# A change to a kernel

A Trainium2 kernel in Tile for eight cores. Each change is traced through the code before it is run; then its result is given, and at the end why.

## The reference

~~~python
import jax
import jax.numpy as jnp
from jax import lax
import numpy as np
D_MODEL = 1024
BATCH = 1
SEQ = 512
DEPTH = 1
CHUNK = 64
Q_BLOCK = 128
EPS = 1e-6
H_M = 4
W_M = D_MODEL // 2
DH_M = W_M // H_M
CONV_K = 4
H_F = 8
W_F = D_MODEL // 2
DH_F = W_F // H_F
D_FF = (8 * D_MODEL + 3 * 256 - 1) // (3 * 256) * 256
IN_SIZES = (W_M, W_M, W_M, W_M, H_M, H_M, W_F, W_F, W_F, H_F, D_MODEL, D_MODEL)
N_IN = sum(IN_SIZES)
MF_OFF = 4 * W_M + H_M
FF_OFF = 4 * W_M + 2 * H_M + 3 * W_F
kernel_name = "hybrid_mlstm_fox_block"
def rmsnorm(x, g):
    xf = x.astype(jnp.float32)
    y = xf * lax.rsqrt(jnp.mean(xf * xf, axis=-1, keepdims=True) + EPS)
    return (y * g.astype(jnp.float32)).astype(x.dtype)
def split_heads(t, n_heads):
    b, s, _ = t.shape
    return t.reshape(b, s, n_heads, -1).transpose(0, 2, 1, 3)
def merge_heads(t):
    b, h, s, d = t.shape
    return t.transpose(0, 2, 1, 3).reshape(b, s, h * d)
def causal_depthwise_conv(u, w, b):
    y = lax.conv_general_dilated(
        u, w[:, None, :].astype(u.dtype), window_strides=(1,),
        padding=[(CONV_K - 1, 0)], dimension_numbers=("NWC", "WIO", "NWC"),
        feature_group_count=u.shape[-1])
    return y + b.astype(u.dtype)
def mlstm_chunkwise(q, k, v, log_i, log_f):
    bsz, nh, s, d = q.shape
    nc = s // CHUNK
    def to_chunks(t):
        t = t.reshape(bsz, nh, nc, CHUNK, *t.shape[3:])
        return jnp.moveaxis(t, 2, 0)
    causal = jnp.tril(jnp.ones((CHUNK, CHUNK), dtype=bool))
    def step(carry, inp):
        c_mat, n_vec, m_prev = carry
        qc, kc, vc, ic, fc = inp
        b = jnp.cumsum(fc, axis=-1)
        log_d = jnp.where(causal, b[..., :, None] - b[..., None, :] + ic[..., None, :], -jnp.inf)
        m_inter = b + m_prev[..., None]
        m_t = jnp.maximum(m_inter, jnp.max(log_d, axis=-1))
        a = jnp.exp(m_inter - m_t)
        s_qk = jnp.einsum("bhtd,bhsd->bhts", qc, kc) * jnp.exp(log_d - m_t[..., None])
        num = a[..., None] * jnp.einsum("bhtk,bhkv->bhtv", qc, c_mat) + jnp.einsum("bhts,bhsv->bhtv", s_qk, vc)
        den = a * jnp.einsum("bhtk,bhk->bht", qc, n_vec) + jnp.sum(s_qk, axis=-1)
        h = num / jnp.maximum(jnp.abs(den), jnp.exp(-m_t))[..., None]
        b_last = b[..., -1]
        log_w = b_last[..., None] - b + ic
        m_new = jnp.maximum(b_last + m_prev, jnp.max(log_w, axis=-1))
        decay = jnp.exp(b_last + m_prev - m_new)
        w = jnp.exp(log_w - m_new[..., None])
        c_new = decay[..., None, None] * c_mat + jnp.einsum("bhs,bhsk,bhsv->bhkv", w, kc, vc)
        n_new = decay[..., None] * n_vec + jnp.einsum("bhs,bhsk->bhk", w, kc)
        return (c_new, n_new, m_new), h
    init = (jnp.zeros((bsz, nh, d, d), jnp.float32),
            jnp.zeros((bsz, nh, d), jnp.float32),
            jnp.zeros((bsz, nh), jnp.float32))
    _, hs = lax.scan(step, init, (to_chunks(q), to_chunks(k), to_chunks(v),
                                  to_chunks(log_i), to_chunks(log_f)))
    return jnp.moveaxis(hs, 0, 2).reshape(bsz, nh, s, d)
def forgetting_attention(q, k, v, log_f):
    s = q.shape[2]
    scale = q.shape[-1] ** -0.5
    cum = jnp.cumsum(log_f, axis=-1)
    outs = []
    for blk in range(s // Q_BLOCK):
        lo = blk * Q_BLOCK
        hi = lo + Q_BLOCK
        logits = (jnp.einsum("bhtd,bhsd->bhts", q[:, :, lo:hi], k[:, :, :hi]) * scale
                  + (cum[:, :, lo:hi, None] - cum[:, :, None, :hi]))
        mask = (lo + jnp.arange(Q_BLOCK))[:, None] >= jnp.arange(hi)[None, :]
        p = jax.nn.softmax(jnp.where(mask, logits, -jnp.inf), axis=-1)
        outs.append(jnp.einsum("bhts,bhsd->bhtd", p, v[:, :, :hi]))
    return jnp.concatenate(outs, axis=2)
def swiglu(h, w_gate, w_up, w_down):
    return (jax.nn.silu(h @ w_gate) * (h @ w_up)) @ w_down
def setup_float32(seed: int = 0) -> dict:
    key = jax.random.key(0)
    ks = jax.random.split(key, 16)
    def dense(k, shape, fan_in):
        return jax.random.normal(k, shape, jnp.float32) * fan_in ** -0.5
    def gain(k, shape):
        return 1.0 + 0.02 * jax.random.normal(k, shape, jnp.float32)
    x = jax.random.normal(ks[0], (BATCH, SEQ, D_MODEL), jnp.float32)
    norm1_g = gain(ks[1], (DEPTH, D_MODEL))
    w_in = dense(ks[2], (DEPTH, D_MODEL, N_IN), D_MODEL)
    b_in = 0.02 * jax.random.normal(ks[3], (DEPTH, N_IN), jnp.float32)
    b_in = b_in.at[:, MF_OFF:MF_OFF + H_M].add(jnp.linspace(3.0, 6.0, H_M))
    b_in = b_in.at[:, FF_OFF:FF_OFF + H_F].add(jnp.linspace(2.0, 6.0, H_F))
    conv_w = dense(ks[4], (DEPTH, CONV_K, 2 * W_M), CONV_K)
    conv_b = 0.02 * jax.random.normal(ks[5], (DEPTH, 2 * W_M), jnp.float32)
    mlstm_norm_g = gain(ks[6], (DEPTH, W_M))
    w_br_mlstm = dense(ks[7], (DEPTH, W_M, D_MODEL), W_M)
    w_br_fox = dense(ks[8], (DEPTH, W_F, D_MODEL), W_F)
    w_out = dense(ks[9], (DEPTH, D_MODEL, D_MODEL), D_MODEL)
    norm2_g = gain(ks[10], (DEPTH, D_MODEL))
    w_gate = dense(ks[11], (DEPTH, D_MODEL, D_FF), D_MODEL)
    w_up = dense(ks[12], (DEPTH, D_MODEL, D_FF), D_MODEL)
    w_down = dense(ks[13], (DEPTH, D_FF, D_MODEL), D_FF)
    norm_f_g = gain(ks[14], (D_MODEL,))
    return {"x": x, "norm1_g": norm1_g, "w_in": w_in, "b_in": b_in,
            "conv_w": conv_w, "conv_b": conv_b, "mlstm_norm_g": mlstm_norm_g,
            "w_br_mlstm": w_br_mlstm, "w_br_fox": w_br_fox, "w_out": w_out,
            "norm2_g": norm2_g, "w_gate": w_gate, "w_up": w_up, "w_down": w_down,
            "norm_f_g": norm_f_g}
def reference_float32(x, norm1_g, w_in, b_in, conv_w, conv_b, mlstm_norm_g, w_br_mlstm,
              w_br_fox, w_out, norm2_g, w_gate, w_up, w_down, norm_f_g):
    f32 = jnp.float32
    split_points = np.cumsum(IN_SIZES)[:-1].tolist()
    for l in range(DEPTH):
        h = rmsnorm(x, norm1_g[l])
        z = h @ w_in[l] + b_in[l]
        mq, mk, mv, mo, mi, mf, fq, fk, fv, ff, gm, gf = jnp.split(z, split_points, axis=-1)
        qk = jax.nn.silu(causal_depthwise_conv(jnp.concatenate([mq, mk], axis=-1), conv_w[l], conv_b[l]))
        mq, mk = qk[..., :W_M], qk[..., W_M:]
        hm = mlstm_chunkwise(
            split_heads(mq, H_M).astype(f32),
            split_heads(mk, H_M).astype(f32) * DH_M ** -0.5,
            split_heads(mv, H_M).astype(f32),
            mi.astype(f32).transpose(0, 2, 1),
            jax.nn.log_sigmoid(mf.astype(f32)).transpose(0, 2, 1))
        hm = hm * lax.rsqrt(jnp.mean(hm * hm, axis=-1, keepdims=True) + EPS)
        y_m = (merge_heads(hm) * mlstm_norm_g[l].astype(f32)
               * jax.nn.sigmoid(mo.astype(f32))).astype(x.dtype)
        hf = forgetting_attention(
            split_heads(fq, H_F).astype(f32),
            split_heads(fk, H_F).astype(f32),
            split_heads(fv, H_F).astype(f32),
            jax.nn.log_sigmoid(ff.astype(f32)).transpose(0, 2, 1))
        y_f = merge_heads(hf).astype(x.dtype)
        mix = jax.nn.sigmoid(gm) * (y_m @ w_br_mlstm[l]) + jax.nn.sigmoid(gf) * (y_f @ w_br_fox[l])
        x = x + mix @ w_out[l]
        x = x + swiglu(rmsnorm(x, norm2_g[l]), w_gate[l], w_up[l], w_down[l])
    return rmsnorm(x, norm_f_g)
_drawn_inputs = setup_float32
def setup_float32(seed=0):
    import zlib
    import numpy as np
    out = dict(_drawn_inputs(seed))
    spreads = {}
    factors = {'norm1_g': 4.34,
     'conv_b': 52.859,
     'mlstm_norm_g': 8.0,
     'norm2_g': 4.102,
     'norm_f_g': 8.235}
    for name, (base, spread) in spreads.items():
        noise = np.random.default_rng([zlib.crc32(name.encode()), seed]).standard_normal(out[name].shape)
        drawn = base * np.exp(spread * noise) if base else spread * noise
        out[name] = jnp.asarray(drawn.astype(out[name].dtype))
    for name, factor in factors.items():
        out[name] = (out[name] * factor).astype(out[name].dtype)
    return out
def setup_inputs():
    return {k: jnp.asarray(v).astype(jnp.bfloat16) for k, v in setup_float32(0).items()}
def reference(**inputs):
    out = reference_float32(**{k: v.astype(jnp.float32) for k, v in inputs.items()})
    return jax.tree.map(lambda v: v.astype(jnp.bfloat16), out)
~~~

## The kernel

This version passes the check below. Parts that the changes do not touch are left out, as marked.

~~~python
from contextlib import ExitStack
from concourse import mybir
import concourse.bass as bass
A = mybir.ActivationFunctionType
OP = mybir.AluOpType
AX = mybir.AxisListType
BF = mybir.dt.bfloat16
F32 = mybir.dt.float32
EPS = 1e-6
NEG = -1e30
def input_shard_spec():
    return {
        "w_gate": (None, None, ("core_a", "core_b", "hbm")),
        "w_up": (None, None, ("core_a", "core_b", "hbm")),
        "w_down": (None, ("core_a", "core_b", "hbm"), None),
    }
def kernel(tc, ins, outs):
    nc = tc.nc
    out = outs[0]
    x = ins["x"]
    V, S, P, T = nc.vector, nc.scalar, nc.gpsimd, nc.tensor
    ds = bass.ds
    with tc.sbuf_pool(name="sb", bufs=1) as pool, tc.psum_pool(name="ps", bufs=6) as pp, ExitStack() as stack, \
            tc.manual_schedule(engines={mybir.EngineType.PE, mybir.EngineType.Activation, mybir.EngineType.DVE, mybir.EngineType.Pool}):
        def sb(shape, dt, name):
            return pool.tile(shape, dt, name=name)
        def bank(name, dt=F32, tag="b"):
            return pp.tile([128, 512 if dt == F32 else 1024], dt, name=name, tag=tag, bufs=6 if tag == "b" else 1)
        NLE, SILU, EXPS = "natural_log_exp_and_others", "silu_and_others", "exp_and_others"
# ... lines 30 to 56 left out
        nrm2 = sb([8, 128], BF, "nrm2")
# ... lines 58 to 63 left out
        xres = sb([64, 1024], BF, "xres")
# ... lines 65 to 74 left out
        wga = sb([128, 8, 352], BF, "wga")
        wup = sb([128, 8, 352], BF, "wup")
# ... lines 77 to 87 left out
        wz = sb([128, 512], BF, "wz")
        V.memset(wz[:], 0.0)
        dum = bank("dum", tag="d")
        def warm(n):
            for _ in range(n):
                T.matmul(dum[:], lhsT=wz[:, 0:128], rhs=wz[:], start=True, stop=True)
        ident = sb([128, 128], BF, "ident")
        P.affine_select(ident[:], wz[:, 0:128], pattern=[[-1, 128]], compare_op=OP.not_equal, fill=1.0, base=0, channel_multiplier=1)
        epsc = sb([128, 1], F32, "epsc")
        V.memset(epsc[:], EPS)
        onesf = sb([128, 1], F32, "onesf")
        V.memset(onesf[:], 1.0)
        ones = sb([128, 512], BF, "ones")
        V.memset(ones[:], 1.0)
        onesb = ones[0:1, 0:128]
# ... lines 103 to 106 left out
        qa = sb([128, 512], BF, "qa")
        ka = sb([128, 512], BF, "ka")
# ... lines 109 to 114 left out
        maskT = sb([128, 128], BF, "maskT")
# ... lines 116 to 118 left out
        vf = sb([128, 4, 65], BF, "vf")
        vm = sb([128, 4, 129], BF, "vm")
# ... lines 121 to 125 left out
        gtr = [sb([128, 8, 64], BF, "gtf"), sb([128, 8, 64], BF, "gtm")]
        h2a = [sb([128, 2, 8, 64], BF, f"h2a{p_}") for p_ in range(4)]
        rsa = sb([128, 8, 64], F32, "rsa")
# ... lines 129 to 135 left out
        nsem = [0]
        def exchange(dst, src, **kw):
            s_ = sem[nsem[0]]
            nsem[0] += 1
            inc = cc.remote_dma_broadcast_einops(dst, src, remote_sem=s_, **kw)
            cc.wait_inc(s_, inc, acquire=[dst])
        def exchange_y(n, src):
            tp = bank(f"yp{n}", BF)
            for i in range(4):
                T.transpose(tp[0:64, i * 128:(i + 1) * 128], src[:, i, :], ident[:])
            V.tensor_copy(yT[n][:], tp[0:64, 0:512])
            exchange(yr[n][:], yT[n][:], rearrange="R (j a) (S t) -> S (R a) j t", sizes=dict(a=16, t=64))
# ... lines 148 to 150 left out
        for nme, off, n in (("mi", pidp // 2 + 2048, 1), ("mf", pidp // 2 + 2052, 1), ("ff", pidp + 3592, 1),
                            ("fq", pidp * 64 + 2056, 64), ("fk", pidp * 64 + 2568, 64),
                            ("mq", (pidp // 2) * 128, 128), ("mk", (pidp // 2) * 128 + 512, 128),
                            ("fv", pidp * 64 + 3080, 64), ("mv", (pidp // 2) * 128 + 1024, 128), ("mo", pidp * 64 + 1536, 64),
                            ("gm", pidp * 128 + 3600, 128), ("gf", pidp * 128 + 4624, 128)):
            if nme == "fv":
                cv = sb([4, 2, 128], BF, "cv")
                cbr = sb([1, 2, 128], BF, "cbr")
                for qk in range(2):
                    P.tensor_copy(cv[:, qk, :], cvw[:, ds((pidp // 2) * 128 + 512 * qk, 128)])
                    P.tensor_copy(cbr[:, qk, :], cvb[:, ds((pidp // 2) * 128 + 512 * qk, 128)])
            P.tensor_copy(brow[0:1, o:o + n], ball[0:1, ds(off, n)])
            seg[nme] = o
            o += n
        misc = bank("misc", tag="g")
        warm(3)
        T.matmul(misc[:, 0:8], lhsT=nrm[:], rhs=ident[0:8, 0:8], start=True, stop=True)
        g1 = sb([128, 8], F32, "g1")
        V.tensor_copy(g1[:], misc[:, 0:8])
# ... lines 170 to 172 left out
        gpv = misc[:, 16:28].rearrange("p (b c) -> p b c", c=3)
        def gate_cols(i):
            for k in range(8):
                T.matmul(gpv[:, i, :], lhsT=hT[:, k, i * 128:(i + 1) * 128], rhs=wg3[:, k, :], start=(k == 0), stop=(k == 7))
        zf = bank("zf")
        def zf_part(h):
            for k in range(8):
                T.matmul(zf[:, h * 256:(h + 1) * 256], lhsT=wfqk[:, k, :], rhs=hT[:, k, h * 256:(h + 1) * 256], start=(h == 0 and k == 0), stop=False)
# ... lines 181 to 194 left out
        rs = sb([128, 4], F32, "rs")
# ... lines 196 to 213 left out
        rbp = bank("rbp")
        def rs_rows():
            for i in range(4):
                for h_, part_ in enumerate((rsh, rsl)):
                    T.matmul(rbp[:, i * 128:(i + 1) * 128], lhsT=part_[:, i:i + 1].broadcast_to([128, 128]), rhs=ident[:], start=(h_ == 0), stop=(h_ == 1))
        def bias_cols():
            for qk in range(2):
                T.matmul(misc[:, 40 + 4 * qk:44 + 4 * qk], lhsT=cv[:, qk, :], rhs=ident[0:4, 0:4], start=True, stop=True)
                T.matmul(misc[:, 52 + qk:53 + qk], lhsT=cbr[0:1, qk, :], rhs=onesb[0:1, 0:1], start=True, stop=True)
            for j, nme in enumerate(("mq", "mk", "gf", "gm")):
                T.matmul(misc[:, 48 + j:49 + j], lhsT=brow[0:1, seg[nme]:seg[nme] + 128], rhs=onesb[0:1, 0:1], start=True, stop=True)
# ... lines 225 to 243 left out
        V.tensor_sub(lsp[:, 1, :], lsf, lsp[:, 0, :])
        def proj(dst, w, nme=None, mid=None):
            for k in range(8):
                T.matmul(dst[:], lhsT=w[:, k, :], rhs=hT[:, k, :], start=(k == 0), stop=(k == 7 and nme is None))
                if mid and k in mid:
                    mid[k]()
            if nme:
                T.matmul(dst[:], lhsT=brow[0:1, seg[nme]:seg[nme] + 128], rhs=ivr[0:1, :], start=False, stop=True)
        cp = misc[:, 32:40]
        def cumsum():
            for h_ in range(2):
                T.matmul(cp[:, 0:8], lhsT=tri[:], rhs=lsp[:, h_, :], start=(h_ == 0), stop=False)
            for h_ in range(2):
                for c in (2, 4, 6):
                    T.matmul(cp[:, c:8], lhsT=ones[:, 0:128], rhs=lsp[:, h_, 0:8 - c], start=False, stop=(h_ == 1 and c == 6))
# ... lines 259 to 264 left out
        rows = bank("rows")
        def splits():
            for i in range(4):
                T.matmul(splp[64:67, i * 128:(i + 1) * 128], lhsT=spl[:, i, :], rhs=ident[:], start=True, stop=True)
            for i in range(4):
                T.matmul(rows[0:1, i * 128:(i + 1) * 128], lhsT=spn[:, i:i + 1], rhs=ident[:], start=True, stop=True)
        def zq(k0, k1):
            for k in range(k0, k1):
                T.matmul(zp0[:], lhsT=wmq[:, k, :], rhs=hT[:, k, :], start=(k == 0), stop=(k == 7))
# ... lines 274 to 284 left out
        V.scalar_tensor_tensor(rem[:], cum[:, :, 1], -1.0, spl[:, :, 0], OP.mult, OP.subtract)
        V.tensor_copy(spl[:, :, 1], rem[:])
        V.tensor_sub(spl[:, :, 2], rem[:], spl[:, :, 1])
        zq(2, 7)
        splits()
        zq(7, 8)
        bias_cols()
        V.scalar_tensor_tensor(qa[0:64, :], zf[0:64, :], 0.125, rsb[0:64, :], OP.mult, OP.mult)
        V.tensor_tensor(ka[0:64, :], zf[64:128, :], rsb[64:128, :], OP.mult)
        cols = sb([128, 14], F32, "cols")
        S.activation(cols[:], misc[:, 40:54], A.Copy)
        diag = sb([128, 8, 128], BF, "diag")
        sw = sb([128, 2, 3], F32, "sw")
        cb = sb([128, 2], F32, "cb")
        gb2 = sb([128, 2], F32, "gb2")
        tv = cols[:, 0:8].rearrange("p (q j) -> p q j", q=2)
        for j in range(4):
            P.tensor_scalar(diag[:, j, :], ident[:], cols[:, j:j + 1], None, OP.mult)
        P.tensor_tensor(sw[:, :, 0:2], tv[:, :, 0:2], tv[:, :, 2:4], OP.add)
        P.tensor_tensor(sw[:, :, 2:3], sw[:, :, 0:1], sw[:, :, 1:2], OP.add)
# ... lines 305 to 312 left out
        nM = sb([1, 512], BF, "nM")
        V.tensor_tensor_scan(nM[:], zrow[:], rows[0:1, :], 0.0, OP.min, OP.min)
        V.tensor_tensor(uq[:, 0, 3:515], zp0[:], rsb[:], OP.mult)
        u = sb([128, 4], F32, "u")
        V.tensor_scalar(u[:], nu[:], -1.0, None, OP.mult)
        zp1 = bank("zp1")
        s1 = [bank("s1a"), bank("s1b"), bank("s1c")]
        reg = {3: (0, 0), 2: (1, 0), 0: (1, 384), 1: (2, 0)}
        nm = sb([128, 4], BF, "nm")
        def scores():
            for i in (3, 1, 2, 0):
                b, c = reg[i]
                n = 128 * (i + 1)
                T.matmul(s1[b][:, c:c + n], lhsT=qa[0:67, i * 128:(i + 1) * 128], rhs=ka[0:67, 0:n], start=True, stop=False)
                T.matmul(s1[b][:, c + n - 128:c + n], lhsT=ident[:], rhs=maskN[:], start=False, stop=True)
# ... lines 328 to 332 left out
        qkT = sb([128, 2, 512], BF, "qkT")
        for qk in range(2):
            cvp = bank(f"cvp{qk}")
            for j in range(4):
                T.matmul(cvp[:], lhsT=diag[:, 4 * qk + j, :], rhs=uq[:, qk, j:j + 512], start=(j == 0), stop=(j == 3))
            S.activation(qkT[:, qk, :], cvp[:], A.Silu, bias=cb[:, qk:qk + 1])
        S.preload_act_table_set(EXPS)
        bdm = sb([128, 4, 128], BF, "bdm")
        P.affine_select(bdm[:], wz[:].rearrange("p (b t) -> p b t", b=4), pattern=[[-1, 4], [0, 128]], compare_op=OP.not_equal, fill=1.0, base=-96, channel_multiplier=1)
        pair = sb([128, 128], F32, "pair")
        P.memset(pair[:], 0.0)
        for d in range(-96, 97, 32):
            P.affine_select(pair[:], pair[:], pattern=[[-1, 128]], compare_op=OP.not_equal, fill=1.0, base=d, channel_multiplier=1)
        selu = sb([128, 2, 32], BF, "selu")
        P.memset(selu[:], 0.0)
        for r in range(8):
            P.affine_select(selu[:], selu[:], pattern=[[1, 2], [-1, 32]], compare_op=OP.not_equal, fill=1.0, base=-32 * r, channel_multiplier=2)
        tho = sb([128, 4, 64], BF, "tho")
        rsh5 = sb([128, 4], F32, "rsh5")
        P.tensor_scalar(rsh5[:], rs[:], 0.5, None, OP.mult)
        def vproj(b):
            vp = bank(f"vp{b}")
            vpv = vp[:].rearrange("p (b c) -> p b c", b=2)
            for i in range(2):
                for k in range(8):
                    T.matmul(vpv[:, i, :], lhsT=hT[:, k, (2 * b + i) * 128:(2 * b + i + 1) * 128], rhs=wvo[:, k, :], start=(k == 0), stop=False)
                T.matmul(vpv[:, i, :], lhsT=ivr[0:1, (2 * b + i) * 128:(2 * b + i + 1) * 128], rhs=brow[0:1, seg["fv"]:seg["fv"] + 256], start=False, stop=True)
            return vpv
        def vevac(b, vpv):
            rb = rs[:, 2 * b:2 * b + 2].unsqueeze(2)
            V.tensor_tensor(vf[:, 2 * b:2 * b + 2, 0:64], vpv[:, :, 0:64], rb.broadcast_to([128, 2, 64]), OP.mult)
            V.tensor_tensor(vm[:, 2 * b:2 * b + 2, 0:128], vpv[:, :, 64:192], rb.broadcast_to([128, 2, 128]), OP.mult)
            for i in range(2):
                S.activation(tho[:, 2 * b + i, :], vpv[:, i, 192:256], A.Tanh, scale=rsh5[:, 2 * b + i:2 * b + i + 1])
        mcp = misc[:, 54:58]
        for i in range(4):
            T.matmul(mcp[:, i:i + 1], lhsT=nM[0:1, i * 128:(i + 1) * 128], rhs=onesb[0:1, 0:1], start=True, stop=True)
        vp0 = vproj(0)
        nmp = misc[96:100, 64:192]
        T.matmul(nmp, lhsT=nm[:], rhs=ident[:], start=True, stop=True)
        V.tensor_tensor(qa[96:100, :].rearrange("p (b t) -> p b t", b=4), nmp.unsqueeze(1).broadcast_to([4, 4, 128]), bdm[96:100], OP.mult)
        reg2 = {0: (0, 0), 1: (1, 0), 3: (1, 384), 2: (2, 0)}
        es = sb([128, 3, 512], BF, "es")
        ebs = [bank("e0"), bank("e1"), bank("e2")]
        for bb, js in ((0, (0,)), (1, (1, 3)), (2, (2,))):
            for j in js:
                c = reg2[j][1]
                n = 512 - 128 * j
                T.matmul(ebs[bb][:, c:c + n], lhsT=onesb, rhs=nM[0:1, j * 128:512], start=True, stop=False)
                T.matmul(ebs[bb][:, c:c + 128], lhsT=ident[:], rhs=maskT[:], start=False, stop=True)
            for j in js:
                c = reg2[j][1]
                n = 512 - 128 * j
                S.activation(es[:, bb, c:c + n], ebs[bb][:, c:c + n], A.Exp, bias=u[:, j:j + 1])
        em = sb([128, 4], F32, "em")
        V.tensor_tensor(em[:], mcp, cum[:, :, 0], OP.subtract)
        V.tensor_scalar(em[:], em[:], 40.0, None, OP.min)
        S.activation(em[:], em[:], A.Exp)
        s2 = [bank("s2a"), bank("s2b"), bank("s2c")]
        pt = sb([128, 3, 512], BF, "pt")
        for j in (0, 1, 3, 2):
            bb, c = reg2[j]
            n = 512 - 128 * j
            T.matmul(s2[bb][:, c:c + n], lhsT=ka[0:100, j * 128:(j + 1) * 128], rhs=qa[0:100, j * 128:512], start=True, stop=False)
            T.matmul(s2[bb][:, c:c + 128], lhsT=ident[:], rhs=maskT[:], start=False, stop=True)
        vevac(0, vp0)
        S.activation(pt[:, 0, :], s2[0][:], A.Exp)
        S.activation(pt[:, 1, :], s2[1][:], A.Exp)
        S.activation(pt[:, 2, 0:256], s2[2][:, 0:256], A.Exp)
        wt = sb([128, 3, 512], BF, "wt")
        sms = [bank("sm0"), bank("sm1"), bank("sm2")]
        for bb, js in ((0, (0,)), (1, (1, 3)), (2, (2,))):
            for j in js:
                c = reg2[j][1]
                n = 512 - 128 * j
                T.matmul(sms[bb][:, c:c + n], lhsT=qkT[:, 1, j * 128:(j + 1) * 128], rhs=qkT[:, 0, j * 128:512], start=True, stop=True)
            n = 512 if bb < 2 else 256
            V.scalar_tensor_tensor(wt[:, bb, 0:n], sms[bb][:, 0:n], 128.0 ** -0.5, es[:, bb, 0:n], OP.mult, OP.mult)
        vp1 = vproj(1)
        vevac(1, vp1)
        mgh = sb([128, 64], F32, "mgh")
# ... lines 414 to 417 left out
        gT = sb([128, 2, 512], BF, "gT")
        gtmp = [sb([128, 512], BF, f"gtmp{g}") for g in range(2)]
        gq = [bank("gq0", tag="g"), None]
        def gates(g, k0, k1):
            for k in range(k0, k1):
                T.matmul(gq[g][:], lhsT=wgg[:, k, 128 - 128 * g:256 - 128 * g], rhs=hT[:, k, :], start=(k == 0), stop=(k == 7))
        def half(h):
            return slice(0, 512) if h is None else slice(256 * h, 256 * h + 256)
        def gmul(g, h=None):
            V.tensor_tensor(gtmp[g][:, half(h)], gq[g][:, half(h)], rsb[:, half(h)], OP.mult)
        def gtanh(g, h=None):
            S.activation(gT[:, g, half(h)], gtmp[g][:, half(h)], A.Tanh, scale=0.5, bias=gb2[:, g:g + 1])
        gates(0, 0, 3)
        fo = bank("fo")
        fov = fo[:, 0:260].rearrange("p (b c) -> p b c", c=65)
        for i in range(4):
            for j in range(i + 1):
                b, c = reg2[j]
                cc_ = c + (i - j) * 128
                T.matmul(fov[:, i, :], lhsT=pt[:, b, cc_:cc_ + 128], rhs=vf[:, j, :], start=(j == 0), stop=(j == i))
        fr = sb([128, 4, 1], F32, "fr")
        V.reciprocal(fr[:], fov[:, :, 64:65])
        yf = sb([128, 4, 64], BF, "yf")
        V.tensor_tensor(yf[:], fov[:, :, 0:64], fr[:].broadcast_to([128, 4, 64]), OP.mult)
        mo = [bank("mo0"), bank("mo1")]
        mov = [t[:, 0:258].rearrange("p (b c) -> p b c", c=129) for t in mo]
        dm = sb([128, 4], F32, "dm")
        ssn = sb([128, 4], F32, "ssn")
        for i in range(4):
            for j in range(i + 1):
                b, c = reg2[j]
                cc_ = c + (i - j) * 128
                T.matmul(mov[i // 2][:, i % 2, :], lhsT=wt[:, b, cc_:cc_ + 128], rhs=vm[:, j, :], start=(j == 0), stop=(j == i))
        for b in range(2):
            S.activation(dm[:, 2 * b:2 * b + 2], mov[b][:, :, 128], A.Abs)
            for i in range(2 * b, 2 * b + 2):
# ... lines 454 to 460 left out
        P.tensor_tensor(st[:], st[:], mhalf[:], OP.pow)
        gmul(0)
        gtanh(0)
        xrT = sb([128, 8, 64], BF, "xrT")
        xtp = bank("xtp", BF)
        for k in range(8):
            T.transpose(xtp[:, k * 64:(k + 1) * 64], xres[:, k * 128:(k + 1) * 128], ident[0:64, 0:64])
        S.activation(xrT[:].rearrange("p k t -> p (k t)"), xtp[:, 0:512], A.Copy)
        g2p = bank("g2p")
        T.matmul(g2p[:, 0:8], lhsT=nrm2[:], rhs=ident[0:8, 0:8], start=True, stop=True)
        g2 = sb([128, 8], F32, "g2")
        V.tensor_copy(g2[:], g2p[:, 0:8])
        ym = sb([128, 4, 64], BF, "ym")
        for i in range(4):
            V.scalar_tensor_tensor(ym[:, i, :], mov[i // 2][:, i % 2, ds((pidv % 2) * 64, 64)], st[:, i:i + 1], go[:, i, :], OP.mult, OP.mult)
        gq[1] = bank("gq1")
        gates(1, 0, 8)
        exchange_y(1, ym)
        exchange(gtr[0][:], gT[:, 0, :], rearrange="R c (S t) -> S c R t", sizes=dict(t=64))
        for h in range(2):
            gmul(1, h)
        for h in range(2):
            gtanh(1, h)
        exchange(gtr[1][:], gT[:, 1, :], rearrange="R c (S t) -> S c R t", sizes=dict(t=64))
        S.preload_act_table_set(NLE)
        for k in range(8):
            S.activation(wga[:, k, :], wga[:, k, :], A.Copy, scale=g2[:, k:k + 1])
        wbr = [wbf, wbm]
        ops_ = [bank("op0"), bank("op1")]
        opv = [t[:, 0:256].rearrange("p (k t) -> p k t", k=4) for t in ops_]
        pm = [sb([128, 8, 64], F32 if g == 0 else BF, f"pm{g}") for g in range(2)]
        for g in range(2):
            bp = bank(f"bp{g}")
            bpv = bp[:].rearrange("p (k t) -> p k t", k=8)
            for k in range(8):
                for j in range(4):
                    T.matmul(bpv[:, k, :], lhsT=wbr[g][:, j, k * 128:(k + 1) * 128], rhs=yr[g][:, j, :], start=(j == 0), stop=(j == 3))
            for hf in range(2):
                kk = slice(4 * hf, 4 * hf + 4)
                V.scalar_tensor_tensor(pm[g][:, kk, :], gtr[g][:, kk, :], 1.0, bpv[:, kk, :], OP.add, OP.mult)
                if g == 1:
                    V.tensor_tensor(pm[1][:, kk, :], pm[1][:, kk, :], pm[0][:, kk, :], OP.add)
        for k in range(6):
            V.tensor_scalar(wup[:, k, :], wup[:, k, :], g2[:, k:k + 1], None, OP.mult)
        for hf in range(2):
            for n in range(8):
                for k in range(4 * hf, 4 * hf + 4):
                    T.matmul(opv[n // 4][:, n % 4, :], lhsT=wo[:, k, n * 128:(n + 1) * 128], rhs=pm[1][:, k, :], start=(k == 0 and n % 4 == 0), stop=(k == 7 and n % 4 == 3))
        x2h = sb([128, 8, 64], BF, "x2h")
        for p_ in range(4):
            kk = slice(2 * p_, 2 * p_ + 2)
            V.scalar_tensor_tensor(x2h[:, kk, :], opv[p_ // 2][:, 2 * (p_ % 2):2 * (p_ % 2) + 2], 0.5, xrT[:, kk, :], OP.mult, OP.add)
            exchange(h2a[p_][:], x2h[:, kk, :], repeat="R p k t -> S p k R t")
        for k in range(6, 8):
            V.tensor_scalar(wup[:, k, :], wup[:, k, :], g2[:, k:k + 1], None, OP.mult)
        x2f = sb([128, 512], F32, "x2f")
        x2l = sb([128, 8, 64], BF, "x2l")
        x2fv = x2f[:].rearrange("p (k t) -> p k t", k=8)
        for p_ in range(2):
            kk = slice(4 * p_, 4 * p_ + 4)
            V.scalar_tensor_tensor(x2fv[:, kk, :], opv[p_], 0.5, xrT[:, kk, :], OP.mult, OP.add)
        sq2 = sb([128, 8, 64], BF, "sq2")
        S.activation(sq2[:].rearrange("p k t -> p (k t)"), x2f[:], A.Square)
        warm(3)
        small = bank("small")
        for k in range(8):
            T.matmul(small[:, 0:64], lhsT=ones[:, 0:128], rhs=sq2[:, k, :], start=(k == 0), stop=(k == 7))
        v2 = sb([128, 64], F32, "v2")
        rs2 = sb([128, 64], F32, "rs2")
        S.activation(v2[:], small[:, 0:64], A.Ln, bias=epsc[:], scale=1.0 / 1024)
        S.activation(rs2[:], v2[:], A.Exp, scale=-0.5)
        S.preload_act_table_set(SILU)
        V.tensor_tensor(x2l[:].rearrange("p k t -> p (k t)"), x2f[:], x2h[:].rearrange("p k t -> p (k t)"), OP.subtract)
        exchange(rsa[:], rs2[:], repeat="R p t -> S p R t")
        rsaf = rsa[:].rearrange("p r t -> p (r t)")
        accs = [bank("acc0", tag="g"), bank("acc1", tag="d")]
        for s_, part_ in enumerate((x2h, x2l)):
            for h in range(2):
                for q in range(2):
                    for c in range(4):
                        T.matmul(accs[h][32 * c:32 * c + 32, q * 128:q * 128 + 128], lhsT=part_[:, 2 * c + q, :].rearrange("p (u h) -> p h u", h=2)[:, h], rhs=ident[:], start=(s_ == 0 and q == 0), stop=False)
        hh = [sb([128, 512], BF, f"hh{b}") for b in range(3)]
        gs = [sb([128, 512], F32, f"gs{b}") for b in range(3)]
        gub = [(bank(f"gb{b}"), bank(f"ub{b}")) for b in range(3)]
        sl = [sb([128, 512], BF, f"sl{b}") for b in range(3)]
        nb = (128, 128, 96)
        for p_ in range(4):
            for gu in range(2):
                for b in range(3):
                    n = nb[b]
                    t, w = gub[b][gu], (wga, wup)[gu]
                    for kk in range(2):
                        k = 2 * p_ + kk
                        T.matmul(t[0:n, :], lhsT=w[:, k, b * 128:b * 128 + n], rhs=h2a[p_][:, kk].rearrange("p r t -> p (r t)"), start=(p_ == 0 and kk == 0), stop=(p_ == 3 and kk == 1))
                    if p_ == 3 and gu == 0:
                        V.tensor_tensor(gs[b][0:n, :], t[0:n, :], rsaf[0:n, :], OP.mult)
                        S.activation(sl[b][0:n, :], gs[b][0:n, :], A.Silu)
                    elif p_ == 3:
                        V.tensor_tensor(hh[b][0:n, :], t[0:n, :], sl[b][0:n, :], OP.mult)
        S.preload_act_table_set(NLE)
        small = bank("rc")
        for i in range(4):
            T.matmul(small[:, i:i + 1], lhsT=rsaf[0:1, :].rearrange("p (m i) -> p i m", i=4)[:, i], rhs=onesf[0:1, 0:1], start=True, stop=True)
        r4 = sb([128, 4], F32, "r4")
        V.tensor_copy(r4[:], small[:, 0:4])
        pieces = [(i, c, c + 512, c == 0) for i in (0, 2, 1) for c in (0, 512)]
        pieces += [(3, 0, 512, True), (3, 512, 768, False), (3, 768, 1024, True)]
        dps = {}
        def down(e, bs):
            i, c0, c1, _ = e
            if e not in dps:
                dps[e] = bank(f"dp{i}{c0}")
            for b in bs:
                n = nb[b]
                lh = hh[b][0:n, :].rearrange("p (m i) -> p i m", i=4)[:, i]
                T.matmul(dps[e][:, 0:c1 - c0], lhsT=lh, rhs=wdn[0:n, b, c0:c1], start=(b == 0), stop=(b == 2))
# ... lines 577 to 608 left out
~~~

## The check

Each version is built for the chip and then run in the instruction-level simulator with its race detector on. The run must end, and the outputs must be finite and agree with the reference within bounds. A version can fail by a data race, a semaphore race, a deadlock, NaN or inf, wrong values, a read of memory that it has not written, or a refusal by the build. The simulator fills memory that was never written with NaN and refuses most reads of bytes that still belong to an earlier tile. Tile gives a tile its slot at its first write; tiles of one tag take their slots in the order in which the code first writes them, while other ready work may be reordered; a deadlock over slots is found when the kernel is built.

## Change 1, to the kernel above

~~~diff
--- before.py
+++ after.py
@@ -154,6 +154,12 @@
                             ("fv", pidp * 64 + 3080, 64), ("mv", (pidp // 2) * 128 + 1024, 128), ("mo", pidp * 64 + 1536, 64),
                             ("gm", pidp * 128 + 3600, 128), ("gf", pidp * 128 + 4624, 128)):
             if nme == "fv":
+                bdm = sb([128, 4, 128], BF, "bdm")
+                P.affine_select(bdm[:], wz[:].rearrange("p (b t) -> p b t", b=4), pattern=[[-1, 4], [0, 128]], compare_op=OP.not_equal, fill=1.0, base=-96, channel_multiplier=1)
+                pair = sb([128, 128], F32, "pair")
+                P.memset(pair[:], 0.0)
+                for d in range(-96, 97, 32):
+                    P.affine_select(pair[:], pair[:], pattern=[[-1, 128]], compare_op=OP.not_equal, fill=1.0, base=d, channel_multiplier=1)
                 cv = sb([4, 2, 128], BF, "cv")
                 cbr = sb([1, 2, 128], BF, "cbr")
                 for qk in range(2):
@@ -162,6 +168,10 @@
             P.tensor_copy(brow[0:1, o:o + n], ball[0:1, ds(off, n)])
             seg[nme] = o
             o += n
+        selu = sb([128, 2, 32], BF, "selu")
+        P.memset(selu[:], 0.0)
+        for r in range(8):
+            P.affine_select(selu[:], selu[:], pattern=[[1, 2], [-1, 32]], compare_op=OP.not_equal, fill=1.0, base=-32 * r, channel_multiplier=2)
         misc = bank("misc", tag="g")
         warm(3)
         T.matmul(misc[:, 0:8], lhsT=nrm[:], rhs=ident[0:8, 0:8], start=True, stop=True)
@@ -285,10 +295,11 @@
         V.scalar_tensor_tensor(rem[:], cum[:, :, 1], -1.0, spl[:, :, 0], OP.mult, OP.subtract)
         V.tensor_copy(spl[:, :, 1], rem[:])
         V.tensor_sub(spl[:, :, 2], rem[:], spl[:, :, 1])
-        zq(2, 7)
+        zq(2, 3)
+        bias_cols()
+        zq(3, 7)
         splits()
         zq(7, 8)
-        bias_cols()
         V.scalar_tensor_tensor(qa[0:64, :], zf[0:64, :], 0.125, rsb[0:64, :], OP.mult, OP.mult)
         V.tensor_tensor(ka[0:64, :], zf[64:128, :], rsb[64:128, :], OP.mult)
         cols = sb([128, 14], F32, "cols")
@@ -297,6 +308,8 @@
         sw = sb([128, 2, 3], F32, "sw")
         cb = sb([128, 2], F32, "cb")
         gb2 = sb([128, 2], F32, "gb2")
+        rsh5 = sb([128, 4], F32, "rsh5")
+        P.tensor_scalar(rsh5[:], rs[:], 0.5, None, OP.mult)
         tv = cols[:, 0:8].rearrange("p (q j) -> p q j", q=2)
         for j in range(4):
             P.tensor_scalar(diag[:, j, :], ident[:], cols[:, j:j + 1], None, OP.mult)
@@ -315,6 +328,8 @@
         V.tensor_tensor(uq[:, 0, 3:515], zp0[:], rsb[:], OP.mult)
         u = sb([128, 4], F32, "u")
         V.tensor_scalar(u[:], nu[:], -1.0, None, OP.mult)
+        um = sb([128, 4, 128], F32, "um")
+        P.affine_select(um[:], u[:].unsqueeze(2).broadcast_to([128, 4, 128]), pattern=[[0, 4], [1, 128]], compare_op=OP.is_ge, fill=NEG, base=0, channel_multiplier=-1)
         zp1 = bank("zp1")
         s1 = [bank("s1a"), bank("s1b"), bank("s1c")]
         reg = {3: (0, 0), 2: (1, 0), 0: (1, 384), 1: (2, 0)}
@@ -337,26 +352,16 @@
                 T.matmul(cvp[:], lhsT=diag[:, 4 * qk + j, :], rhs=uq[:, qk, j:j + 512], start=(j == 0), stop=(j == 3))
             S.activation(qkT[:, qk, :], cvp[:], A.Silu, bias=cb[:, qk:qk + 1])
         S.preload_act_table_set(EXPS)
-        bdm = sb([128, 4, 128], BF, "bdm")
-        P.affine_select(bdm[:], wz[:].rearrange("p (b t) -> p b t", b=4), pattern=[[-1, 4], [0, 128]], compare_op=OP.not_equal, fill=1.0, base=-96, channel_multiplier=1)
-        pair = sb([128, 128], F32, "pair")
-        P.memset(pair[:], 0.0)
-        for d in range(-96, 97, 32):
-            P.affine_select(pair[:], pair[:], pattern=[[-1, 128]], compare_op=OP.not_equal, fill=1.0, base=d, channel_multiplier=1)
-        selu = sb([128, 2, 32], BF, "selu")
-        P.memset(selu[:], 0.0)
-        for r in range(8):
-            P.affine_select(selu[:], selu[:], pattern=[[1, 2], [-1, 32]], compare_op=OP.not_equal, fill=1.0, base=-32 * r, channel_multiplier=2)
         tho = sb([128, 4, 64], BF, "tho")
-        rsh5 = sb([128, 4], F32, "rsh5")
-        P.tensor_scalar(rsh5[:], rs[:], 0.5, None, OP.mult)
-        def vproj(b):
+        def vproj(b, mid=None):
             vp = bank(f"vp{b}")
             vpv = vp[:].rearrange("p (b c) -> p b c", b=2)
             for i in range(2):
                 for k in range(8):
                     T.matmul(vpv[:, i, :], lhsT=hT[:, k, (2 * b + i) * 128:(2 * b + i + 1) * 128], rhs=wvo[:, k, :], start=(k == 0), stop=False)
                 T.matmul(vpv[:, i, :], lhsT=ivr[0:1, (2 * b + i) * 128:(2 * b + i + 1) * 128], rhs=brow[0:1, seg["fv"]:seg["fv"] + 256], start=False, stop=True)
+                if i == 0 and mid:
+                    mid()
             return vpv
         def vevac(b, vpv):
             rb = rs[:, 2 * b:2 * b + 2].unsqueeze(2)
@@ -367,47 +372,51 @@
         mcp = misc[:, 54:58]
         for i in range(4):
             T.matmul(mcp[:, i:i + 1], lhsT=nM[0:1, i * 128:(i + 1) * 128], rhs=onesb[0:1, 0:1], start=True, stop=True)
-        vp0 = vproj(0)
+        T.matmul(misc[:, 58:66], lhsT=nrm2[:], rhs=ident[0:8, 0:8], start=True, stop=True)
+        eb = bank("eb")
+        T.matmul(eb[:], lhsT=onesb, rhs=nM[0:1, :], start=True, stop=True)
         nmp = misc[96:100, 64:192]
-        T.matmul(nmp, lhsT=nm[:], rhs=ident[:], start=True, stop=True)
+        vp0 = vproj(0, lambda: T.matmul(nmp, lhsT=nm[:], rhs=ident[:], start=True, stop=True))
         V.tensor_tensor(qa[96:100, :].rearrange("p (b t) -> p b t", b=4), nmp.unsqueeze(1).broadcast_to([4, 4, 128]), bdm[96:100], OP.mult)
-        reg2 = {0: (0, 0), 1: (1, 0), 3: (1, 384), 2: (2, 0)}
+        g2 = sb([128, 8], F32, "g2")
+        V.tensor_copy(g2[:], misc[:, 58:66])
+        reg2 = {0: (1, 0), 2: (1, 384), 1: (2, 0)}
+        def blk(t, j, i):
+            if i == j:
+                return t[:, 0, j * 128:(j + 1) * 128]
+            b, c = reg2[j]
+            c += (i - j - 1) * 128
+            return t[:, b, c:c + 128]
         es = sb([128, 3, 512], BF, "es")
-        ebs = [bank("e0"), bank("e1"), bank("e2")]
-        for bb, js in ((0, (0,)), (1, (1, 3)), (2, (2,))):
-            for j in js:
-                c = reg2[j][1]
-                n = 512 - 128 * j
-                T.matmul(ebs[bb][:, c:c + n], lhsT=onesb, rhs=nM[0:1, j * 128:512], start=True, stop=False)
-                T.matmul(ebs[bb][:, c:c + 128], lhsT=ident[:], rhs=maskT[:], start=False, stop=True)
-            for j in js:
-                c = reg2[j][1]
-                n = 512 - 128 * j
-                S.activation(es[:, bb, c:c + n], ebs[bb][:, c:c + n], A.Exp, bias=u[:, j:j + 1])
+        ebs = sb([128, 4, 128], F32, "ebs")
+        V.tensor_tensor(ebs[:], eb[:].rearrange("p (j t) -> p j t", j=4), um[:], OP.add)
+        for j in (0, 2, 1):
+            b, c = reg2[j]
+            S.activation(es[:, b, c:c + 384 - 128 * j], eb[:, (j + 1) * 128:512], A.Exp, bias=u[:, j:j + 1])
+        S.activation(es[:, 0, :], ebs[:].rearrange("p j t -> p (j t)"), A.Exp)
         em = sb([128, 4], F32, "em")
         V.tensor_tensor(em[:], mcp, cum[:, :, 0], OP.subtract)
         V.tensor_scalar(em[:], em[:], 40.0, None, OP.min)
-        S.activation(em[:], em[:], A.Exp)
         s2 = [bank("s2a"), bank("s2b"), bank("s2c")]
         pt = sb([128, 3, 512], BF, "pt")
-        for j in (0, 1, 3, 2):
-            bb, c = reg2[j]
-            n = 512 - 128 * j
-            T.matmul(s2[bb][:, c:c + n], lhsT=ka[0:100, j * 128:(j + 1) * 128], rhs=qa[0:100, j * 128:512], start=True, stop=False)
-            T.matmul(s2[bb][:, c:c + 128], lhsT=ident[:], rhs=maskT[:], start=False, stop=True)
+        def pairs(banks, lhs, rhs, masked):
+            for j in range(4):
+                T.matmul(banks[0][:, j * 128:(j + 1) * 128], lhsT=lhs(j), rhs=rhs(j, j + 1), start=(j == 0), stop=(j == 3 and not masked))
+            if masked:
+                T.matmul(banks[0][:], lhsT=ident[:], rhs=maskT[:].unsqueeze(1).broadcast_to([128, 4, 128]), start=False, stop=True)
+            for j in (0, 2, 1):
+                b, c = reg2[j]
+                T.matmul(banks[b][:, c:c + 384 - 128 * j], lhsT=lhs(j), rhs=rhs(j + 1, 4), start=True, stop=True)
+        pairs(s2, lambda j: ka[0:100, j * 128:(j + 1) * 128], lambda i0, i1: qa[0:100, i0 * 128:i1 * 128], True)
         vevac(0, vp0)
-        S.activation(pt[:, 0, :], s2[0][:], A.Exp)
-        S.activation(pt[:, 1, :], s2[1][:], A.Exp)
-        S.activation(pt[:, 2, 0:256], s2[2][:, 0:256], A.Exp)
+        for b, n in ((0, 512), (1, 512), (2, 256)):
+            S.activation(pt[:, b, 0:n], s2[b][:, 0:n], A.Exp)
+        S.activation(em[:], em[:], A.Exp)
         wt = sb([128, 3, 512], BF, "wt")
         sms = [bank("sm0"), bank("sm1"), bank("sm2")]
-        for bb, js in ((0, (0,)), (1, (1, 3)), (2, (2,))):
-            for j in js:
-                c = reg2[j][1]
-                n = 512 - 128 * j
-                T.matmul(sms[bb][:, c:c + n], lhsT=qkT[:, 1, j * 128:(j + 1) * 128], rhs=qkT[:, 0, j * 128:512], start=True, stop=True)
-            n = 512 if bb < 2 else 256
-            V.scalar_tensor_tensor(wt[:, bb, 0:n], sms[bb][:, 0:n], 128.0 ** -0.5, es[:, bb, 0:n], OP.mult, OP.mult)
+        pairs(sms, lambda j: qkT[:, 1, j * 128:(j + 1) * 128], lambda i0, i1: qkT[:, 0, i0 * 128:i1 * 128], False)
+        for b, n in ((0, 512), (1, 512), (2, 256)):
+            V.scalar_tensor_tensor(wt[:, b, 0:n], sms[b][:, 0:n], 128.0 ** -0.5, es[:, b, 0:n], OP.mult, OP.mult)
         vp1 = vproj(1)
         vevac(1, vp1)
         mgh = sb([128, 64], F32, "mgh")
@@ -432,9 +441,7 @@
         fov = fo[:, 0:260].rearrange("p (b c) -> p b c", c=65)
         for i in range(4):
             for j in range(i + 1):
-                b, c = reg2[j]
-                cc_ = c + (i - j) * 128
-                T.matmul(fov[:, i, :], lhsT=pt[:, b, cc_:cc_ + 128], rhs=vf[:, j, :], start=(j == 0), stop=(j == i))
+                T.matmul(fov[:, i, :], lhsT=blk(pt, j, i), rhs=vf[:, j, :], start=(j == 0), stop=(j == i))
         fr = sb([128, 4, 1], F32, "fr")
         V.reciprocal(fr[:], fov[:, :, 64:65])
         yf = sb([128, 4, 64], BF, "yf")
@@ -445,9 +452,7 @@
         ssn = sb([128, 4], F32, "ssn")
         for i in range(4):
             for j in range(i + 1):
-                b, c = reg2[j]
-                cc_ = c + (i - j) * 128
-                T.matmul(mov[i // 2][:, i % 2, :], lhsT=wt[:, b, cc_:cc_ + 128], rhs=vm[:, j, :], start=(j == 0), stop=(j == i))
+                T.matmul(mov[i // 2][:, i % 2, :], lhsT=blk(wt, j, i), rhs=vm[:, j, :], start=(j == 0), stop=(j == i))
         for b in range(2):
             S.activation(dm[:, 2 * b:2 * b + 2], mov[b][:, :, 128], A.Abs)
             for i in range(2 * b, 2 * b + 2):
@@ -461,30 +466,18 @@
         P.tensor_tensor(st[:], st[:], mhalf[:], OP.pow)
         gmul(0)
         gtanh(0)
-        xrT = sb([128, 8, 64], BF, "xrT")
-        xtp = bank("xtp", BF)
-        for k in range(8):
-            T.transpose(xtp[:, k * 64:(k + 1) * 64], xres[:, k * 128:(k + 1) * 128], ident[0:64, 0:64])
-        S.activation(xrT[:].rearrange("p k t -> p (k t)"), xtp[:, 0:512], A.Copy)
-        g2p = bank("g2p")
-        T.matmul(g2p[:, 0:8], lhsT=nrm2[:], rhs=ident[0:8, 0:8], start=True, stop=True)
-        g2 = sb([128, 8], F32, "g2")
-        V.tensor_copy(g2[:], g2p[:, 0:8])
         ym = sb([128, 4, 64], BF, "ym")
         for i in range(4):
             V.scalar_tensor_tensor(ym[:, i, :], mov[i // 2][:, i % 2, ds((pidv % 2) * 64, 64)], st[:, i:i + 1], go[:, i, :], OP.mult, OP.mult)
+        exchange(gtr[0][:], gT[:, 0, :], rearrange="R c (S t) -> S c R t", sizes=dict(t=64))
         gq[1] = bank("gq1")
         gates(1, 0, 8)
+        gmul(1, 0)
         exchange_y(1, ym)
-        exchange(gtr[0][:], gT[:, 0, :], rearrange="R c (S t) -> S c R t", sizes=dict(t=64))
-        for h in range(2):
-            gmul(1, h)
+        gmul(1, 1)
         for h in range(2):
             gtanh(1, h)
         exchange(gtr[1][:], gT[:, 1, :], rearrange="R c (S t) -> S c R t", sizes=dict(t=64))
-        S.preload_act_table_set(NLE)
-        for k in range(8):
-            S.activation(wga[:, k, :], wga[:, k, :], A.Copy, scale=g2[:, k:k + 1])
         wbr = [wbf, wbm]
         ops_ = [bank("op0"), bank("op1")]
         opv = [t[:, 0:256].rearrange("p (k t) -> p k t", k=4) for t in ops_]
@@ -495,12 +488,21 @@
             for k in range(8):
                 for j in range(4):
                     T.matmul(bpv[:, k, :], lhsT=wbr[g][:, j, k * 128:(k + 1) * 128], rhs=yr[g][:, j, :], start=(j == 0), stop=(j == 3))
+            if g == 0:
+                xrT = sb([128, 8, 64], BF, "xrT")
+                xtp = bank("xtp", BF)
+                for k in range(8):
+                    T.transpose(xtp[:, k * 64:(k + 1) * 64], xres[:, k * 128:(k + 1) * 128], ident[0:64, 0:64])
+                S.activation(xrT[:].rearrange("p k t -> p (k t)"), xtp[:, 0:512], A.Copy)
+                S.preload_act_table_set(NLE)
+                for k in range(8):
+                    S.activation(wga[:, k, :], wga[:, k, :], A.Copy, scale=g2[:, k:k + 1])
             for hf in range(2):
                 kk = slice(4 * hf, 4 * hf + 4)
                 V.scalar_tensor_tensor(pm[g][:, kk, :], gtr[g][:, kk, :], 1.0, bpv[:, kk, :], OP.add, OP.mult)
                 if g == 1:
                     V.tensor_tensor(pm[1][:, kk, :], pm[1][:, kk, :], pm[0][:, kk, :], OP.add)
-        for k in range(6):
+        for k in range(3):
             V.tensor_scalar(wup[:, k, :], wup[:, k, :], g2[:, k:k + 1], None, OP.mult)
         for hf in range(2):
             for n in range(8):
@@ -511,8 +513,6 @@
             kk = slice(2 * p_, 2 * p_ + 2)
             V.scalar_tensor_tensor(x2h[:, kk, :], opv[p_ // 2][:, 2 * (p_ % 2):2 * (p_ % 2) + 2], 0.5, xrT[:, kk, :], OP.mult, OP.add)
             exchange(h2a[p_][:], x2h[:, kk, :], repeat="R p k t -> S p k R t")
-        for k in range(6, 8):
-            V.tensor_scalar(wup[:, k, :], wup[:, k, :], g2[:, k:k + 1], None, OP.mult)
         x2f = sb([128, 512], F32, "x2f")
         x2l = sb([128, 8, 64], BF, "x2l")
         x2fv = x2f[:].rearrange("p (k t) -> p k t", k=8)
@@ -521,48 +521,55 @@
             V.scalar_tensor_tensor(x2fv[:, kk, :], opv[p_], 0.5, xrT[:, kk, :], OP.mult, OP.add)
         sq2 = sb([128, 8, 64], BF, "sq2")
         S.activation(sq2[:].rearrange("p k t -> p (k t)"), x2f[:], A.Square)
-        warm(3)
         small = bank("small")
-        for k in range(8):
-            T.matmul(small[:, 0:64], lhsT=ones[:, 0:128], rhs=sq2[:, k, :], start=(k == 0), stop=(k == 7))
-        v2 = sb([128, 64], F32, "v2")
-        rs2 = sb([128, 64], F32, "rs2")
-        S.activation(v2[:], small[:, 0:64], A.Ln, bias=epsc[:], scale=1.0 / 1024)
-        S.activation(rs2[:], v2[:], A.Exp, scale=-0.5)
-        S.preload_act_table_set(SILU)
-        V.tensor_tensor(x2l[:].rearrange("p k t -> p (k t)"), x2f[:], x2h[:].rearrange("p k t -> p (k t)"), OP.subtract)
-        exchange(rsa[:], rs2[:], repeat="R p t -> S p R t")
-        rsaf = rsa[:].rearrange("p r t -> p (r t)")
         accs = [bank("acc0", tag="g"), bank("acc1", tag="d")]
-        for s_, part_ in enumerate((x2h, x2l)):
+        def acc_part(s_, part_):
             for h in range(2):
                 for q in range(2):
                     for c in range(4):
                         T.matmul(accs[h][32 * c:32 * c + 32, q * 128:q * 128 + 128], lhsT=part_[:, 2 * c + q, :].rearrange("p (u h) -> p h u", h=2)[:, h], rhs=ident[:], start=(s_ == 0 and q == 0), stop=False)
+        acc_part(0, x2h)
+        V.tensor_tensor(x2l[:].rearrange("p k t -> p (k t)"), x2f[:], x2h[:].rearrange("p k t -> p (k t)"), OP.subtract)
+        for k in range(3, 8):
+            V.tensor_scalar(wup[:, k, :], wup[:, k, :], g2[:, k:k + 1], None, OP.mult)
+        rsaf = rsa[:].rearrange("p r t -> p (r t)")
+        def row_scales():
+            for k in range(8):
+                T.matmul(small[:, 0:64], lhsT=ones[:, 0:128], rhs=sq2[:, k, :], start=(k == 0), stop=(k == 7))
+            v2 = sb([128, 64], F32, "v2")
+            rs2 = sb([128, 64], F32, "rs2")
+            S.activation(v2[:], small[:, 0:64], A.Ln, bias=epsc[:], scale=1.0 / 1024)
+            S.activation(rs2[:], v2[:], A.Exp, scale=-0.5)
+            S.preload_act_table_set(SILU)
+            exchange(rsa[:], rs2[:], repeat="R p t -> S p R t")
         hh = [sb([128, 512], BF, f"hh{b}") for b in range(3)]
         gs = [sb([128, 512], F32, f"gs{b}") for b in range(3)]
         gub = [(bank(f"gb{b}"), bank(f"ub{b}")) for b in range(3)]
         sl = [sb([128, 512], BF, f"sl{b}") for b in range(3)]
         nb = (128, 128, 96)
-        for p_ in range(4):
-            for gu in range(2):
-                for b in range(3):
-                    n = nb[b]
-                    t, w = gub[b][gu], (wga, wup)[gu]
-                    for kk in range(2):
-                        k = 2 * p_ + kk
-                        T.matmul(t[0:n, :], lhsT=w[:, k, b * 128:b * 128 + n], rhs=h2a[p_][:, kk].rearrange("p r t -> p (r t)"), start=(p_ == 0 and kk == 0), stop=(p_ == 3 and kk == 1))
-                    if p_ == 3 and gu == 0:
-                        V.tensor_tensor(gs[b][0:n, :], t[0:n, :], rsaf[0:n, :], OP.mult)
-                        S.activation(sl[b][0:n, :], gs[b][0:n, :], A.Silu)
-                    elif p_ == 3:
-                        V.tensor_tensor(hh[b][0:n, :], t[0:n, :], sl[b][0:n, :], OP.mult)
+        order = [(p_, gu, b) for p_ in range(2) for gu in range(2) for b in range(3)]
+        order += [(p_, 0, b) for p_ in (2, 3) for b in range(3)] + [(p_, 1, b) for b in range(3) for p_ in (2, 3)]
+        for e in order:
+            p_, gu, b = e
+            n = nb[b]
+            t, w = gub[b][gu], (wga, wup)[gu]
+            for kk in range(2):
+                k = 2 * p_ + kk
+                T.matmul(t[0:n, :], lhsT=w[:, k, b * 128:b * 128 + n], rhs=h2a[p_][:, kk].rearrange("p r t -> p (r t)"), start=(p_ == 0 and kk == 0), stop=(p_ == 3 and kk == 1))
+            if e == (0, 0, 2):
+                row_scales()
+            elif e == (0, 1, 2):
+                acc_part(1, x2l)
+                r4 = sb([128, 4], F32, "r4")
+                rsd = sb([128, 4, 128], F32, "rsd")
+                V.tensor_tensor(rsd[:], rsaf.rearrange("p (m i) -> p i m", i=4), ident[:].unsqueeze(1).broadcast_to([128, 4, 128]), OP.mult)
+                V.tensor_reduce(r4[:], rsd[:], AX.X, OP.add)
+            elif p_ == 3 and gu == 0:
+                V.tensor_tensor(gs[b][0:n, :], t[0:n, :], rsaf[0:n, :], OP.mult)
+                S.activation(sl[b][0:n, :], gs[b][0:n, :], A.Silu)
+            elif p_ == 3:
+                V.tensor_tensor(hh[b][0:n, :], t[0:n, :], sl[b][0:n, :], OP.mult)
         S.preload_act_table_set(NLE)
-        small = bank("rc")
-        for i in range(4):
-            T.matmul(small[:, i:i + 1], lhsT=rsaf[0:1, :].rearrange("p (m i) -> p i m", i=4)[:, i], rhs=onesf[0:1, 0:1], start=True, stop=True)
-        r4 = sb([128, 4], F32, "r4")
-        V.tensor_copy(r4[:], small[:, 0:4])
         pieces = [(i, c, c + 512, c == 0) for i in (0, 2, 1) for c in (0, 512)]
         pieces += [(3, 0, 512, True), (3, 512, 768, False), (3, 768, 1024, True)]
         dps = {}
~~~

### Trace

1. Hunks in order.
 - `bdm`, `pair` and `selu` builds move into and just after the bias loop on Pool.
 - `bias_cols()` moves between `zq(2, 3)` and `zq(3, 7)`. It writes `misc` columns 40:54.
 - `rsh5` moves earlier. `um` [128,4,128] F32 is new, on Pool.
 - `vproj` gains `mid`. A matmul of `nrm2` goes to `misc[:, 58:66]`, and the new bank `eb` (tag "b") replaces `e0..e2`. The `nmp` matmul goes inside `vproj(0)`. `g2` is copied from `misc[:, 58:66]`.
 - `reg2`, `blk`, `pairs`, `ebs` give a new layout for `es`, `pt`, `wt`.
 - `xrT`/`xtp` and the `wga` scaling move into the `g == 0` trip. Exchanges and `gmul` are reordered.
 - `wup` scaling splits 3 + 5. `acc_part(1, x2l)` and `row_scales` are placed inside the gate/up order. `r4` comes from a masked reduce on Vector instead of bank "rc".

2. Moved Pool builds. `wz` is set by `V.memset(wz[:], 0.0)` near the top, and `bdm` reads it afterwards. `pair` and `selu` are memset before their selects. The readers of `bdm` come later, at `qa[96:100]`. Every byte has its writer ahead of its reader, under the same name.

3. `bias_cols` earlier. It reads `cv`, `cbr` and `brow`, all written by Pool in the loop. Columns 40:54 are then read by `S.activation(cols[:], misc[:, 40:54], A.Copy)`, still later. `start=True` clears only bits in the bank, not data, as the Trainium skill's PSUM page states, so finished `cp` values in 32:40 survive. The `cumsum` group closes before `cum` is read by the `rem` line, which stands before this point, so no open group loses its bits.

4. `um`. The value is kept where 0·j + t − p >= 0, otherwise NEG. For p = 5, t = 4 the fill enters; for t = 5, `u` stays. That is the causal diagonal block. Pool reads and writes SBUF only, so the operands are legal. `ebs = eb + um` takes one PSUM input on Vector, legal as well. exp of about −1e30 is 0, finite.

5. Layout. For j = 0 the off-diagonal region is bank 1, columns 0:384; j = 2 has n = 128 at 384:512; j = 1 has n = 256 in bank 2 at 0:256. `blk(t, 0, 3)` gives c = 0 + 2·128 = 256, inside. `blk(t, 2, 3)` gives 384. `blk(t, 1, 3)` gives 128. `eb[:, (j + 1) * 128:512]` has width 384 − 128j, equal to the destination. All 512, 512 and 256 columns are written before the reads.

6. `pairs` flags. Bank 0: j = 0 starts, j = 1..3 do not. Their columns are disjoint, with bits cleared by j = 0, so they overwrite. The masked matmul then adds over all 512. In bank 1, the j = 2 `start=True` clears bits of columns 0:384 whose single matmul is already complete; the data remains. Values hold.

7. The `misc` columns after the change. Writes in PE order:
 `T.matmul(misc[:, 58:66], lhsT=nrm2[:], rhs=ident[0:8, 0:8], ...)` fills columns 58..65 on all 128 partitions with the `norm2_g` columns: column 58 + k holds chunk k.
 Then `nmp = misc[96:100, 64:192]` and, inside `vproj(0, ...)`, `T.matmul(nmp, lhsT=nm[:], rhs=ident[:], start=True, stop=True)` writes partitions 96..99, columns 64..191.
 Question: do the two overlap? 58 + 8 = 66, so columns 64 and 65 lie in both. On partitions 96..99 chunks k = 6 and 7 are hit.

8. Which is read when? The `qa[96:100]` operation reads `nmp` first; then `V.tensor_copy(g2[:], misc[:, 58:66])`, after the `nmp` matmul in program order on both sides. The dependency on the tile makes the copy wait for the latest writer of the overlapped bytes, and Vector has already waited for `nmp` for `qa`. So the copy sees the later data. `nmp[b, t]` = `nm[t, b]`, hence `g2[96 + b, 6]` = `nm[0, b]` and `g2[96 + b, 7]` = `nm[1, b]`. The `start=True` matmul overwrites, so nothing of the gain is left. `nmp` itself, read by `qa`, is intact because it was written last.

9. Effect. `g2` scales `wga[:, k, :]` (ACT, all k) and `wup[:, k, :]` (Vector, all k). Eight of 1024 input channels take a gain of `nm` in place of a `norm2_g` value around 4.1. The lines that fill `nm` are left out; its use beside the attention scores marks it as row statistics, one per token, unrelated to the gain. With `norm1_g` about 4.34 the scores have a spread of order 19, so `nm` is probably several units or tens, possibly negative. A replaced gain of even −5 shifts the gate and up sums by about sqrt(8/1024)·9/4.1, near 0.19 of their size; the MLP term is large against the residual. All of it is finite.

10. Slots of tag "b" around it. First writes run `eb`, `vp0`, `s2a..c`, `sm0`, then `sm1` on a freed slot. `eb` is freed by `ebs` and the three Exp activations, which need only `eb`, `um` and `u`; `vp0` by `vevac(0)`, queued before the `wt` work. No cycle. `gq0` (tag "g") needs `misc` released; all its readers, `g2` included, precede it.

11. Gate/up stage. `bank("small")` is called early but first written inside `row_scales`, after `gb0..gb2`. Order: gb0, gb1, gb2, small, ub0, ub1, ub2: seven tiles over six slots. `ub2` needs a release; `small` is released by the Ln activation, whose matmuls precede `ub2` on PE and whose `sq2` input is earlier on ACT. This resolves.

12. `r4`. `rsaf` viewed p i m, times `ident` on p = m, summed over m, gives `rsaf[p, 4p + i]`, the wanted row scale; every row of `rsa` carries the same vector. The Vector operation waits for the `rsa` exchange, issued at (0, 0, 2), ahead of it. `acc_part(1, x2l)` follows the `x2l` subtraction, so its data exists.

13. Exchanges. `gtr[0]` now goes before `exchange_y(1)`; `nsem` shifts identically on every core, and each exchange pairs its own semaphore with its own wait. `gmul(1, 0)` needs `gates(1, 0, 8)`, which precedes it. The `wga` scaling needs `g2`, copied long before. The SBUF growth is about 6 KiB per partition (`um`, `ebs`, `rsd`); the total cannot be formed from the printed lines.

14. Weighing. The overlap in steps 7 and 8 occurs on every schedule, is ordered (hence no race), reads written bytes, and gives finite results. No earlier refusal, deadlock or race is visible in the printed lines. The forecast is wrong values through `g2`, with the remaining doubt resting on the size of `nm` against the bound.

Verdict before the run: it gives wrong values (chance of passing: 6 in 100).

### Result

The version gave wrong values.

~~~text
AssertionError: relative error 1.346106e+00 > 2e-2
assert 1.3461056320384324 < 0.02
~~~

## Trying a fix

Steps 7 and 8 found it: the `nrm2` product fills `misc` columns 58 to 65, and `nmp` overwrites 64 and 65 on partitions 96 to 99 before `g2` is copied. Eight wrong gains, likely large row statistics, fit the error 1.346 against 0.02. Copying `g2` before `vproj(0)` needs no unseen column.

~~~diff
--- before.py
+++ after.py
@@ -374,4 +374,6 @@
             T.matmul(mcp[:, i:i + 1], lhsT=nM[0:1, i * 128:(i + 1) * 128], rhs=onesb[0:1, 0:1], start=True, stop=True)
         T.matmul(misc[:, 58:66], lhsT=nrm2[:], rhs=ident[0:8, 0:8], start=True, stop=True)
+        g2 = sb([128, 8], F32, "g2")
+        V.tensor_copy(g2[:], misc[:, 58:66])
         eb = bank("eb")
         T.matmul(eb[:], lhsT=onesb, rhs=nM[0:1, :], start=True, stop=True)
@@ -379,6 +381,4 @@
         vp0 = vproj(0, lambda: T.matmul(nmp, lhsT=nm[:], rhs=ident[:], start=True, stop=True))
         V.tensor_tensor(qa[96:100, :].rearrange("p (b t) -> p b t", b=4), nmp.unsqueeze(1).broadcast_to([4, 4, 128]), bdm[96:100], OP.mult)
-        g2 = sb([128, 8], F32, "g2")
-        V.tensor_copy(g2[:], misc[:, 58:66])
         reg2 = {0: (1, 0), 2: (1, 384), 1: (2, 0)}
         def blk(t, j, i):
~~~

The copy now precedes the `nmp` matmul in the code, so the matmul must wait for it and `g2` keeps all 1024 gains. The `qa` operation still reads `nmp` afterwards. The new wait closes no cycle, since the copy depends only on earlier work, and no tile or column is added. What remains is a second value fault in the new layouts or in left-out lines, which looks unlikely. Chance of passing: 88 in 100.

The patched version passed the check.

The pass confirms that the overlap was the fault; the patched version was not run on a chip. It cures it: `g2` is read before columns 64 and 65 are reused. The price is that the `nmp` matmul, and the second half of `vproj(0)` behind it, wait for Vector's copy. Starting `nmp` at column 66 would also part them, if left-out lines spare columns 192 and 193. That `nm` is large was a guess at left-out lines.

## Why change 1 failed

By the Trainium skill's PSUM page a matmul with `first_mm`, which the first of an accumulation group carries, overwrites its output elements whatever they held. Tile orders a read after the latest earlier writer of its bytes, so the accesses are ordered and no detector objects, yet the value is lost. Before the change the gain sat in a bank of its own, `g2p`, which `nmp` could not reach. A chip would overwrite the same words and give wrong values too (not run).

The trace in hindsight. Steps 7 and 8 decided it, and they hold: 58 + 8 = 66 passes 64, and the copy follows the second writer. The size estimate in step 9 rested on the left-out lines that fill `nm`, and was a guess; the measured error is larger than its "near 0.19" for the sums would suggest, though the two are not the same quantity. The patched version keeps `um`, the new layout, the moved exchanges and the seven tiles over six slots unchanged, so its pass settles, in the build and the simulator, the doubts closed in steps 4 to 6 and 10 to 13, including the SBUF total that could not be formed.

To carry over. When a change parks a new result in a shared PSUM bank, add up start plus width and compare the columns and partitions with each other slice of that bank. Where two slices overlap, the one written first must be read for the last time before the other is written, as `g2` is in the patched version.
